# A change to a kernel

A Trainium2 kernel in raw Bass. Each change is traced through the code before it is run; then its result is given, and at the end why.

## The inputs

From the reference program:

~~~python
D_MODEL = 1024
BATCH = 1
SEQ = 1024
DEPTH = 1
D_MIX = D_MODEL
C_CONV = D_MIX // 4
C_POOL = D_MIX // 4
C_ATTN = D_MIX - C_CONV - C_POOL
DIFF_HEADS = 4
DIFF_HEAD_DIM = C_ATTN // (2 * DIFF_HEADS)
CONV_WIDTH = 31
POOL_WINDOWS = (2, 4, 8, 16)
POOL_GROUP = C_POOL // len(POOL_WINDOWS)
N_IN = 2 * C_CONV + C_POOL + 3 * C_ATTN
N_EXPERT_GROUPS = 4
EXPERTS_PER_GROUP = 4
N_EXPERTS = N_EXPERT_GROUPS * EXPERTS_PER_GROUP
D_EXPERT = D_MODEL // 4
MOE_TOP_K = 2
ATTN_BLOCK = 128
NORM_EPS = 1e-6
DEPTH_2 = 2
PLE_DIM = 256
EPS = 1e-6
MLA_HEADS = 4
MLA_Q_RANK = 384
MLA_KV_RANK = 256
MLA_NOPE = 128
MLA_ROPE = 64
MLA_V = 128
MLA_WIDTH = MLA_HEADS * MLA_V
ROPE_THETA = 10000.0
Q_BLOCK = 128
GLA_HEADS = 4
GLA_DK = 64
GLA_DV = 128
GLA_WIDTH = GLA_HEADS * GLA_DV
GLA_GATE_RANK = 16
GLA_TAU = 16.0
GLA_CHUNK = 64
D_MIX_2 = MLA_WIDTH + GLA_WIDTH
D_IN = sum(IN_SPLITS)
_drawn_inputs = setup_inputs
def setup_inputs(seed=0):
    out = dict(first_inputs(seed))
    for name, value in second_inputs(seed + 1).items():
        if name != "x":
            out[name + "_2"] = value
    return out
def setup_inputs(seed=0):
    import zlib
    import numpy as np
    out = dict(_drawn_inputs(seed))
    spreads = {}
    factors = {'conv_b': 3.333,
     'conv_ln_g': 4.686,
     'conv_ln_b': 5.549,
     'conv_pw_b': 3.004,
     'pool_scale': 4.021,
     'q_norm_g': 4.034,
     'k_norm_g': 3.552,
     'attn_sub_norm_g': 2.822,
     'router_g_b': 7.978,
     'router_e_b': 8.0,
     'ln_mix_2': 3.304,
     'mla_q_norm_2': 8.0,
     'mla_kv_norm_2': 8.0,
     'gla_b_gate_fwd_2': 4.463,
     'gla_b_gate_bwd_2': 4.271,
     'gla_out_norm_2': 6.697,
     'ple_norm_2': 8.0,
     'final_norm_2': 2.791}
    for name, (base, spread) in spreads.items():
        noise = np.random.default_rng([zlib.crc32(name.encode()), seed]).standard_normal(out[name].shape)
        drawn = base * np.exp(spread * noise) if base else spread * noise
        out[name] = __import__('jax').numpy.asarray(drawn.astype(out[name].dtype))
    for name, factor in factors.items():
        out[name] = (out[name] * factor).astype(out[name].dtype)
    return out
~~~

## The kernel

This version passes the check below. Parts that the changes do not touch are left out, as marked.

~~~python
from contextlib import ExitStack
import numpy as np
import concourse.bass as bass
from concourse import mybir
F32 = mybir.dt.float32
F32R = mybir.dt.float32r
I32 = mybir.dt.int32
U32 = mybir.dt.uint32
ALU = mybir.AluOpType
ACT = mybir.ActivationFunctionType
AX = mybir.AxisListType
ds = bass.ds
P = 128
S = 1024
D = 1024
NT = S // P
KD = D // P
HALF = 512
# ... lines 19 to 32 left out
C_CQ, C_CKV, C_KR, C_GA, C_GQ, C_GK, C_GV, C_LR, C_GG = 0, 384, 640, 704, 1216, 1472, 1728, 2240, 2272
# ... lines 34 to 37 left out
V_AG, V_FG, V_CB, V_LG, V_LB, V_PB, V_PS, V_QG, V_KG, V_SG, V_CW = 0, 8, 16, 18, 20, 22, 24, 26, 27, 28, 29
NV1 = V_CW + 2 * TAPS
L_MIX, L_PLE, L_QN, L_KVN, L_GB, L_GO = 0, 8, 16, 19, 21, 25
# ... lines 41 to 57 left out
class Chain:
    def __init__(self, eng, semaphore, base=0):
        self.eng, self.semaphore, self.base, self.n = eng, semaphore, base, 0
    def link(self, ins):
        self.n += 1
        ins.then_inc(self.semaphore, 1)
        self.eng.wait_ge(self.semaphore, self.base + self.n)
def settle(eng, semaphore):
    eng.sem_inc(semaphore, 1)
def accumulate(pe, o, pairs):
    last = len(pairs) - 1
    for i, (l, r) in enumerate(pairs):
        mm = pe.matmul(o, l, r, start=(i == 0), stop=(i == last))
    return mm
def accumulate_split(pe, o, parts, before=None):
    last = len(parts) - 1
    for i, (lh, ll, rh, rl) in enumerate(parts):
# ... lines 75 to 78 left out
        mm = pe.matmul(o, ll, rh, start=False, stop=(i == last))
    return mm
def program(nc, A, out):
    ctx = ExitStack()
    with ctx:
        def sb(name, shape, dt=F32):
            return ctx.enter_context(nc.sbuf_tensor(name, shape, dt))
        def sem(name):
            return ctx.enter_context(nc.semaphore(name))
        def sems(name, n):
            return [sem(f"{name}{i}") for i in range(n)]
# ... lines 90 to 92 left out
        MIX = sb("MIX", [P, KD, S])
        WF = sb("WF", [P, 4, KD, P])
        WT = sb("WT", [P, 2, KD, HALF])
        X = sb("X", [P, 10240])
        xn = sb("xn", [P, 2, D])
# ... lines 98 to 102 left out
        X_at = big + 3 * row + 4 * 4 * KD * P + 4 * 2 * KD * HALF
        WF_at, WT_at = big + 3 * row, big + 3 * row + 4 * 4 * KD * P
# ... lines 105 to 109 left out
        wu_hi = nc.alloc_sbuf_tensor_at("WU_hi", [P, 2, KD, P], F32R, offset=X_at + 4 * 9 * S)
        Hr = nc.alloc_sbuf_tensor_at("H_lo", [P, NT, KD, P], F32R, offset=big)
        cq_hi = nc.alloc_sbuf_tensor_at("CQ_hi", [P, 3, S], F32R, offset=WT_at)
        cq_lo = nc.alloc_sbuf_tensor_at("CQ_lo", [P, 3, S], F32R, offset=X_at)
        uq_hi = [nc.alloc_sbuf_tensor_at("UQa_hi", [P, 3, 2 * P], F32R, offset=WF_at + 4 * 3328),
                 nc.alloc_sbuf_tensor_at("UQb_hi", [P, 3, 2 * P], F32R, offset=X_at + 4 * 5 * S)]
        uq_lo = [nc.alloc_sbuf_tensor_at("UQa_lo", [P, 3, 2 * P], F32R, offset=WF_at + 4 * 2048),
                 nc.alloc_sbuf_tensor_at("UQb_lo", [P, 3, 2 * P], F32R, offset=WF_at)]
        PTr = [nc.alloc_sbuf_tensor_at("PTa", [P, 2, KD, 2 * P], F32R, offset=WT_at + 4 * 4 * S),
               nc.alloc_sbuf_tensor_at("PTb", [P, 2, KD, 2 * P], F32R, offset=X_at + 4 * 6 * S)]
        w1_hi = [(nc.alloc_sbuf_tensor_at("W1a_hi", [P, 4, HALF], F32R, offset=X_at + 4 * 8 * S),
# ... lines 121 to 126 stand in the diff
        vec2 = sb("vec2", [P, LAYERS + 1, NV2])
        vl = sb("vl", [P, NV2])
        kc = sb("kc", [P, NK])
        eps = sb("eps", [P, 1])
        mhalf = sb("mhalf", [P, 8])
        ss = sb("ss", [P, 8])
        rs = sb("rs", [P, 8])
        stat = sb("stat", [P, 64])
# ... lines 135 to 141 stand in the diff
        ps = ctx.enter_context(nc.psum_tensor("ps", [P, 8, HALF], F32))
        psf = ps[:, :, :].rearrange("p b n -> p (b n)")
        def bank(b, n=HALF, at=0):
            return ps[:, b, at:at + n]
        def quads(b):
            return ps[:, b, :].rearrange("p (c n) -> p c n", n=P)
# ... lines 148 to 154 left out
        WTf = WT[:, :, :, :].rearrange("p s k n -> p (s k n)")
        WFf = WF[:, :, :, :].rearrange("p s k n -> p (s k n)")
        def slot(flat, i, n=1):
            return flat[:, i * S:(i + n) * S]
# ... lines 159 to 175 left out
        on = xn[:, 0, 0:384].rearrange("p (b q) -> p b q", b=3)
# ... lines 177 to 229 left out
        q_dup = [slot(X, 0), slot(X, 1)]
        k_dup = [slot(X, 2), slot(X, 3)]
        cum, la, gt, q_in, sqg = (slot(X, i) for i in range(4, 9))
        wgs = small[:, :].rearrange("p (h n) -> p h n", h=4)
        refs, lasts, decay = (marks[:, 16 * i:16 * i + 16] for i in range(3))
        k_in = slot(WTf, 0)
        q_even, q_odd = slot(WTf, 2), slot(WTf, 3)
        kv = slot(WTf, 4, 2).rearrange("p (c v) -> p c v", c=NCH)
        st = slot(WTf, 6, 2).rearrange("p (c v) -> p c v", c=NCH)
        ks, Asum, Af, Ab = (MIX[:, i, :] for i in range(4))
        kv_pairs = kv.rearrange("p (t r) v -> p t r v", r=2)
# ... lines 241 to 247 stand in the diff
        c_q = [slot(X, i) for i in range(3)]
        c_kv = [slot(X, 3), slot(X, 4)]
        kr = slot(X, 5)
        sq_q = [slot(X, 6), slot(X, 7), slot(WTf, 0)]
        sq_kv = [xn[:, 1, :], slot(X, 8)]
        r_q, r_kv = slot(WTf, 4), slot(X, 6)
# ... lines 254 to 256 left out
        rot = WTf[0:64, 3 * S:3 * S + HALF]
        p_tok = slot(WFf, 0, 2).rearrange("p (t c) -> p t c", t=NT)
        wpp = slot(WFf, 2, 2).rearrange("p (c n) -> p c n", c=2)
        pT = slot(X, 4, 2).rearrange("p (c t) -> p c t", c=2)
        sgp = slot(WFf, 0).rearrange("p (b n) -> p b n", b=2)
        fgain = rope[:, :]
        krr = slot(X, 8)
# ... lines 264 to 270 stand in the diff
                UNITS += [("gv", h, C_GV + h * P, P), ("gg", h, C_GG + h * P, P)]
        UNITS += [("cq", i, C_CQ + i * P, P) for i in range(3)] + [("ckv", i, C_CKV + i * P, P) for i in range(2)]
# ... lines 273 to 279 stand in the diff
        STEPS = 4 * NT + 2
        for g in range(STEPS):
            if g // NT + 1 < 4 and g < 4 * NT:
                FILLS.append(("p", g // NT + 1, g % NT))
# ... lines 284 to 288 left out
        const_in, ag_in, idready = sem("const_in"), sem("ag_in"), sem("idready")
        n_ss, n_rs, n_xn = sem("n_ss"), sem("n_rs"), sem("n_xn")
        n_tp, n_ht = sem("n_tp"), sem("n_ht")
        pool_chain, dve_chain, act_chain = sem("pool_chain"), sem("dve_chain"), sem("act_chain")
        b_w, b_ready, b_evac = sems("b_w", 3), sem("b_ready"), sems("b_evac", 2)
        p_ready = sem("p_ready")
        c_w, c_ready, c_evac = sems("c_w", 2), sem("c_ready"), sem("c_evac")
        c_red, c_rs, c_qn, c_tp, c_tev = (sem(n) for n in ("c_red", "c_rs", "c_qn", "c_tp", "c_tev"))
        cv_dve, pool_d = sem("cv_dve"), sem("pool_d")
        pl_ready, pl_evac = sem("pl_ready"), sem("pl_evac")
        ln_pe, ln_dve, ln_act = sem("ln_pe"), sem("ln_dve"), sem("ln_act")
        pw_ready, pw_evac = sem("pw_ready"), sem("pw_evac")
        lam_e, padded = sem("lam_e"), sem("padded")
        pw_in = sem("pw_in")
        s_ready, s_max, s_neg, e_ready, a_ready, t_ready, at_evac, o_ready, o_cp, o_n, ot_ready, ot_evac = (
            sem(n) for n in ("s_ready", "s_max", "s_neg", "e_ready", "a_ready", "t_ready", "at_evac",
                             "o_ready", "o_cp", "o_n", "ot_ready", "ot_evac"))
        wo_w, wo_ready, wo_evac = sems("wo_w", 2), sem("wo_ready"), sem("wo_evac")
        xn_st = sems("xn_st", 2)
        rw_zero, rw_in, rt_ready, rt_cp, rt_tp = (
            sem(n) for n in ("rw_zero", "rw_in", "rt_ready", "rt_cp", "rt_tp"))
        rx, rx_done, rm_ready, rp_ready, slots_set, slots_init, slots_in, experts_set = (
            sem(n) for n in ("rx", "rx_done", "rm_ready", "rp_ready", "slots_set", "slots_init", "slots_in", "experts_set"))
        iotas = sem("iotas")
        m_wgu, m_wd, m_hg, m_sc = (sems(n, 2) for n in ("m_wgu", "m_wd", "m_hg", "m_sc"))
        m_tab, m_tok, m_dst = sem("m_tab"), sem("m_tok"), sem("m_dst")
        m_xt, m_ht, m_gu, m_sg, m_act, m_at, m_aT, m_dn, m_y = (
            sem(n) for n in ("m_xt", "m_ht", "m_gu", "m_sg", "m_act", "m_at", "m_aT", "m_dn", "m_y"))
        h_in = sem("h_in")
        comb = sem("comb")
# ... lines 319 to 324 stand in the diff
        C_DONE = 2 * NT
        cqh_ready, cql_ready, uqh_ready, uql_ready, pt_hi = c_red, c_rs, c_qn, c_tp, c_tev
        u_w, u_ready, u_evac = sems("u_w", 2), sem("u_ready"), sems("u_evac", 2)
        g_pe, g_act, g_dve = sem("g_pe"), sem("g_act"), sem("g_dve")
        GLA_STEPS = {g_pe: [("z", 0)], g_act: [("t", 0), ("e", 0)], g_dve: [("d", 0), ("k", 0), ("q", 0)]}
        for h in range(4):
            more = h < 3
            GLA_STEPS[g_pe] += [("a", h), ("kt", h), ("kv", h)] + [("z", h + 1)] * more + [("o", h), ("ms", h)]
            GLA_STEPS[g_act] += [("ks", h), ("kvc", h)] + [("t", h + 1), ("e", h + 1)] * more + [("sq", h), ("r", h)]
            GLA_STEPS[g_dve] += [("am", h), ("st", h)] + [("d", h + 1), ("k", h + 1), ("q", h + 1)] * more + [("done", h)]
# ... lines 335 to 338 left out
        l_ms, l_r, l_c = sem("l_ms"), sem("l_r"), sem("l_c")
        wh_ready, wl_ready, mx_hi, mx_lo = sem("wh_ready"), sem("wl_ready"), sem("mx_hi"), sem("mx_lo")
        uw, f_ready, f_evac = sems("uw", 2), sem("f_ready"), sems("f_evac", 2)
        a_s, a_neg, a_e, a_p, a_t, a_tev = sem("a_s"), sem("a_neg"), sem("a_e"), sem("a_p"), sems("a_t", 2), sems("a_tev", 2)
        p_in, p_tp, p_ev, pg_ready, pg_sg, pg_evac = sem("p_in"), sem("p_tp"), sem("p_ev"), sem("pg_ready"), sem("pg_sg"), sem("pg_evac")
        f_out, out_st = sem("f_out"), sem("out_st")
        settled = sem("settled")
        block = ctx.enter_context(nc.Block())
        def nt_act(act, N, t, ready, stored=None, squares=None, scale=True):
            if t < NT:
                act.wait_ge(*ready(t))
                if squares is None:
                    act.wait_ge(n_tp, N * NT + (t + 1))
                elif t >= 1:
                    act.wait_ge(n_ss, N * NT + t)
                act.activation(xn[:, t % 2, :] if squares is None else squares, H[:, t, :], ACT.Square, accum_out=ss[:, t:t + 1]).then_inc(n_ss, 1)
            if t >= 1 and scale:
                act.wait_ge(n_rs, N * NT + t)
                act.wait_ge(n_tp, N * NT + t)
                if stored is not None:
                    act.wait_ge(stored[(t - 1) % 2], 16 * ((t - 1) // 2) + 16)
                act.activation(xn[:, (t - 1) % 2, :], H[:, t - 1, :], ACT.Copy, scale=rs[:, t - 1:t]).then_inc(n_xn, 1)
        def nt_pool(pool, chain, N, scale=False):
            for t in range(NT):
# ... lines 363 to 366 left out
                if scale:
                    pool.wait_ge(n_rs, N * NT + t + 1)
                    pool.wait_ge(n_tp, N * NT + t + 1)
                    pool.tensor_scalar(xn[:, t % 2, :], H[:, t, :], rs[:, t:t + 1], None, ALU.mult).then_inc(n_xn, 1)
# ... lines 371 to 376 left out
        def nt_dve(dve, N, t, gain, to=HT):
# ... lines 378 to 449 left out
        def unit_evac(L, u, half):
            return L * NU + (u + 2)
# ... lines 452 to 459 left out
        def _(sp):
# ... lines 461 to 466 left out
            for u in range(6):
                c, kind = u // 3, u % 3
# ... lines 469 to 530 left out
            def load_gu(i, o):
                e, p = expert(i, o), o % 2
                wait_past(sp, m_gu, i * 2 + (o - 1))
                sp.dma_start(WT[:, p, :, 0:DE], A["w_gate"][0, ds(e, 1)].rearrange("a (k p) c -> p (a k) c", p=P)).then_inc(m_wgu[p], 16)
                sp.dma_start(WT[:, p, :, DE:2 * DE], A["w_up"][0, ds(e, 1)].rearrange("a (k p) c -> p (a k) c", p=P)).then_inc(m_wgu[p], 16)
            def load_d(i, o):
                e, p = expert(i, o), o % 2
                wait_past(sp, m_dn, i * 2 + (o - 1))
                sp.dma_start(wd[:, p, :, :], A["w_down"][0, ds(e, 1)].rearrange("a (k p) c -> p (a k) c", p=P)).then_inc(m_wd[p], 16)
# ... lines 540 to 556 left out
            def layer(L):
                win = A["w_in_2"][ds(L, 1)].rearrange("a (k p) c -> p (a k) c", p=P)
                def up_weights(h):
# ... lines 560 to 564 left out
                    sp.dma_start(ukv[s], A["w_ukv_2"][ds(L, 1), :, h * 256:h * 256 + 256].rearrange("a (k p) c -> p (a k) c", p=P)).then_inc(uw[s], 16)
                for u, (kind, i, c0, n) in enumerate(UNITS):
                    if u >= 2:
                        sp.wait_ge(u_ready, L * 2 * NU + 2 * (u - 1))
                        settle(sp, settled)
                    if u == 1:
                        for t in range(NT):
                            sp.wait_ge(h_in, L * NT + (t + 1))
                            settle(sp, settled)
                            sp.dma_start(h_dram[t * P:(t + 1) * P, :], H[:, t, :]).then_inc(h_st[2 * t // NT], 16)
                        sp.wait_ge(h_in, L * NT + NT)
                        settle(sp, settled)
# ... lines 577 to 591 stand in the diff
                    sp.wait_ge(f_ready, L * NF + FI[("p", h - 2, 7)] + 1)
                    up_weights(h)
                sp.wait_ge(f_ready, L * NF + FI[("p", 3, 7)] + 1)
                sp.dma_start(WT[:, 0, :, :], A["w_out_2"][ds(L, 1), :, 0:HALF].rearrange("a (k p) c -> p (a k) c", p=P)).then_inc(wo_w[0], 16)
                sp.wait_ge(f_ready, L * NF + FI[("v", 14, 0)] + 1)
                sp.dma_start(WT[:, 1, :, :], A["w_out_2"][ds(L, 1), :, HALF:D].rearrange("a (k p) c -> p (a k) c", p=P)).then_inc(wo_w[1], 16)
# ... lines 598 to 600 left out
                settle(sp, settled)
# ... lines 602 to 605 left out
                sp.dma_start(p_tok, A["p_2"][ds(L, 1), 0].rearrange("a (t p) c -> p (a t) c", p=P)).then_inc(p_in, 16)
                sp.dma_start(wpp, A["w_ple_proj_2"][ds(L, 1)].rearrange("a (k p) c -> p (a k) c", p=P)).then_inc(p_in, 16)
# ... lines 608 to 612 left out
            sp.dma_start(fgain, A["final_norm_2"].rearrange("(a d) -> a d", a=1).to_broadcast([P, D])).then_inc(row_in, 16)
# ... lines 614 to 618 left out
        def _(pool):
            chain = Chain(pool, pool_chain)
            chain.link(pool.memset(ident[:, :], 0.0))
            pool.affine_select(out=ident[:, :], in_=ident[:, :], pattern=[[-1, P]], compare_op=ALU.not_equal, fill=1.0,
                               base=0, channel_multiplier=1).then_inc(idready, 1)
            pool.memset(ones[:, :], 1.0).then_inc(idready, 1)
# ... lines 625 to 629 left out
            pool.affine_select(out=shared[:, 0:S], in_=shared[:, 0:S], pattern=[[-1, S]], compare_op=ALU.is_ge, fill=NEG,
                               base=S - P, channel_multiplier=1).then_inc(idready, 1)
# ... lines 632 to 640 left out
            for c in range(2):
# ... lines 642 to 649 left out
                for lo, ww in ((0, wA), (64, wB)):
# ... lines 651 to 655 left out
                    last = pool.tensor_tensor(pp[r, 2 * PADP:W0], ww[r, 2 * PADP:W0], pp[r, 2 * PADP:W0], ALU.subtract)
# ... lines 657 to 701 left out
            base = chain.n
            def gather(i, o):
# ... lines 704 to 706 left out
                pool.tensor_copy(tok_of[:, p, 0:1], tabs[:, ds(i * 2 + o, 1), 0:1].rearrange("p a c -> p (a c)")).then_inc(m_tok, 1)
# ... lines 708 to 713 left out
            def scatter(i, o):
# ... lines 715 to 717 left out
                pool.tensor_copy(dst_of[:, p, 0:1], tabs[:, ds(i * 2 + o, 1), 1:2].rearrange("p a c -> p (a c)")).then_inc(m_dst, 1)
# ... lines 719 to 728 left out
            for o in range(3):
                gather(0, o)
            experts(pool, expert_pool)
            pool.wait_ge(v2_in, 16 * 14)
# ... lines 733 to 739 stand in the diff
                    w, n = 1 - u % 2, UNITS[u][3]
                    pool.wait_ge(uh_ready, L * NU + (u + 1))
                    settle(pool, settled)
                    pool.tensor_tensor(WFr[:, w, :, 0:n], WF[:, w, :, 0:n], wu_hi[:, w, :, 0:n].bitcast(F32), ALU.subtract).then_inc(ul_ready, 1)
# ... lines 744 to 756 stand in the diff
                pool.wait_ge(*gla(L, "kt", 3))
                pool.wait_ge(ul_ready, L * NU + 16)
                settle(pool, settled)
                pool.tensor_copy(kr[64:P, :], kr0).then_inc(z_ready, 1)
                pool.wait_ge(z_ready, L * 5 + 3)
# ... lines 762 to 776 stand in the diff
            with nc.allow_non_contiguous_dma(reason="a gain, one value a partition"):
                act.dma_start(vec1[:, V_AG:V_AG + 8], A["attn_norm_g"][0].rearrange("(c p) -> p c", p=P)).then_inc(ag_in, 16)
            for t in range(NT):
                nt_act(act, 0, t, lambda t: (x_in[t], 16), squares=psf[:, 6 * HALF:8 * HALF], scale=False)
# ... lines 781 to 790 left out
            for c in range(2):
# ... lines 792 to 799 left out
                for half in range(2):
                    n = 6 * c + 4 + half
                    act.wait_ge(b_ready, n + 1)
                    act.activation(p_pad[:, c, PADP + half * HALF:PADP + (half + 1) * HALF], bank(n % 2), ACT.Copy).then_inc(b_evac[n % 2], 1)
                    if c == 0:
                        b_hi(act, 3 + half)
            act.drain().then_inc(p_ready, 4)
            act.wait_ge(lam_e, 1)
            act.activation(lam4[:, 2:4], lam4[:, 0:2], ACT.Exp).then_inc(lam_e, 1)
            for n in range(3 * NT):
                act.wait_ge(c_ready, n + 1)
                if n < 2 * NT:
# ... lines 812 to 815 left out
                    act.activation(xn[:, n % 2, 0:HALF], bank(n % 2), ACT.Square).then_inc(c_evac, 1)
                else:
                    act.activation(V1[:, n - 2 * NT, :], bank(n % 2), ACT.Copy).then_inc(c_evac, 1)
# ... lines 819 to 891 left out
            def expert_act(i, o):
                t = i * 2 + o
                if has(i, o - 1):
# ... lines 895 to 897 left out
                    act.activation(actT[:, p, :, :], quads(4)[:, 0:2, :], ACT.Copy).then_inc(m_aT, 1)
# ... lines 899 to 902 left out
                if has(i, o - 1):
                    act.wait_ge(m_dn, t)
                    wait_past(act, m_sc[p], i * 16 + 16 * ((o - 1) // 2))
                    act.activation(yb[:, p, :], psf[:, 6 * HALF:8 * HALF], ACT.Copy).then_inc(m_y, 1)
            experts(act, expert_act)
            for half in range(2):
                act.sem_inc(u_evac[half], 1)
                act.sem_inc(f_evac[half], 1)
            PER = 4 * 2 + 4 + 2
            def rows_hi(act, L, t):
                act.wait_ge(n_ht, ht_ready(L * 2 + 2, t + 1))
                ts = slice(t * P, (t + 1) * P)
                act.activation(HTr[:, :, ts], MIX[:, :, ts], ACT.Copy).then_inc(mx_hi, 1)
# ... lines 916 to 919 left out
            def layer(L):
                hc = Chain(act, act_chain, L * PER)
                def unit_hi(u):
                    w, n = 1 - u % 2, UNITS[u][3]
                    act.wait_ge(u_w[u % 2], L * 16 * W_LAYER[u % 2] + 16 * W_SOFAR[u])
                    act.activation(wu_hi[:, w, :, 0:n], WF[:, w, :, 0:n], ACT.Copy).then_inc(uh_ready, 1)
                act.wait_ge(vl_ready, L + 1)
                act.wait_ge(n_tp, L * 2 * NT + (3 * NT + 1))
# ... lines 928 to 932 left out
                def evac(kind, i, between=None):
                    u = UI[(kind, i)]
                    for half in range(2):
                        hs = slice(half * HALF, (half + 1) * HALF)
                        act.wait_ge(u_ready, L * 2 * NU + 2 * u + half + 1)
# ... lines 938 to 945 stand in the diff
                            dup, scale = (q_dup, 64 ** -0.5) if kind == "gq" else (k_dup, 1.0)
                            for h in range(2):
                                for r in range(2):
                                    o = act.activation(dup[h][64 * r:64 * r + 64, hs], ps[64 * h:64 * h + 64, half, :], ACT.Copy, scale=scale)
                        if kind == "gv":
                            o = act.activation(gv[i % 2][:, hs], bank(half), ACT.Copy)
                        if kind == "gg":
                            o = act.activation(MIX[:, 4 + i, hs], bank(half), ACT.Silu)
                        if kind == "ga":
                            o = act.activation(MIX[:, i, hs], bank(half), ACT.Silu)
                        if kind in ("cq", "ckv"):
                            if (kind, i) == ("cq", 0):
                                act.wait_ge(*gla(L, "q", 3))
                            if (kind, i) == ("ckv", 0):
                                act.wait_ge(hz_ready, L + 1)
                            if (kind, i) == ("ckv", 1):
                                act.wait_ge(*gla(L, "done", 3))
# ... lines 963 to 969 stand in the diff
                            between()
                    if kind == "gv":
                        for half in range(2):
                            act.wait_ge(v_tp, L * 8 + (2 * i + half + 1))
                            act.activation(gv[i % 2][:, half * HALF:(half + 1) * HALF], bank(half), ACT.Copy).then_inc(v_ev, 1)
                def gate(h):
# ... lines 976 to 978 left out
                    for half in range(2):
                        hs, bias = slice(half * HALF, (half + 1) * HALF), vl[:, L_GB + h:L_GB + h + 1]
# ... lines 981 to 984 left out
                    act.activation(gt, gt, ACT.Ln, bias=ones[:, 0:1]).then_inc(g_act, 1)
# ... lines 986 to 1014 left out
                def inv_rms(to, b, width, done):
                    for half in range(2):
                        o = act.activation(to[:, half * HALF:(half + 1) * HALF], bank(b + half), ACT.Ln, scale=1.0 / width, bias=eps[:, 0:1])
                    hc.link(o)
                    act.activation(to, to, ACT.Exp, scale=-0.5).then_inc(done, 1)
# ... lines 1020 to 1036 left out
                    if h < 3:
                        exps(h + 1)
                    square(h)
                    evac(*under[h][2], between=lambda: rms(h))
                evac("ckv", 1)
# ... lines 1042 to 1049 stand in the diff
                def up_hi(h):
                    act.wait_ge(uw[h % 2], L * 128 + 64 * (h // 2) + 64)
                    act.activation(uq_hi[h % 2][:, :, :], uq[h % 2], ACT.Copy).then_inc(uqh_ready, 1)
# ... lines 1053 to 1058 stand in the diff
                    kind, h, j = FILLS[f]
                    if kind != "p" or j in (2, 3):
                        return
                    act.wait_ge(f_ready, L * NF + f + 1)
                    to = HTr[:, 4 * (h % 2) + (0, 0, None, None, 2, 2, 3, 3)[j], (j % 2) * HALF:(j % 2 + 1) * HALF]
                    act.activation(to, bank(f % 2), ACT.Copy).then_inc(fh_ready, 1)
                def weights_hi(i, k):
# ... lines 1066 to 1068 left out
                    act.activation(w_hi[n][:, k, :], WT[:, n, k, :], ACT.Copy).then_inc(wh_ready, 1)
                def mix_hi(t):
                    ts = slice(t * P, (t + 1) * P)
                    act.activation(HTr[:, :, ts], MIX[:, :, ts], ACT.Copy).then_inc(mx_hi, 1)
# ... lines 1073 to 1078 left out
                for g in range(STEPS):
# ... lines 1080 to 1090 left out
                    if 1 <= g <= 4 * NT:
                        q = g - 1
                        G = q // 2
                        if G >= 2 and q % 2 == 0:
                            act.wait_ge(f_ready, L * NF + FI[("v", G - 2, 0)] + 1)
                        for i in range(2):
                            act.wait_ge(a_t[i], L * 4 * NT + q + 1)
                            act.activation(PTr[G % 2][:, 0, 4 * i:4 * i + 4, (q % 2) * P:(q % 2 + 1) * P], quads(6 + i), ACT.Copy).then_inc(pt_hi, 1)
# ... lines 1099 to 1144 left out
        def _(pe):
# ... lines 1146 to 1149 left out
            for u in range(6):
                pe.wait_ge(wl_ready, u + 1)
                for half in range(2):
                    n, hs = 2 * u + half, slice(half * HALF, (half + 1) * HALF)
# ... lines 1154 to 1201 left out
            for g in range(NB + 5):
                if g < NB:
# ... lines 1204 to 1207 left out
                    for j in range((W + HALF - 1) // HALF):
                        w = min(HALF, W - j * HALF)
                        for m in range(2):
                            r = slice(64 * m, 64 * m + 64)
                            mm = pe.matmul(bank(2 * m + j, w), qT[r, h, b * P:(b + 1) * P], kT[r, h, j * HALF:j * HALF + w], start=True, stop=True)
# ... lines 1213 to 1272 left out
            def gate_up(i, o, ks):
# ... lines 1274 to 1278 left out
                for k in ks:
                    mm = pe.matmul(bank(2 + p), hgT[:, p, k, :], WT[:, p, k, :], start=(k == 0), stop=(k == KD - 1))
# ... lines 1281 to 1288 left out
            def down(i, o):
# ... lines 1290 to 1293 left out
                for n in range(2):
                    mm = accumulate(pe, bank(6 + n), [(actT[:, p, k, :], wd[:, p, k, n * HALF:(n + 1) * HALF]) for k in range(2)])
                mm.then_inc(m_dn, 1)
# ... lines 1297 to 1311 left out
            def layer(L):
                def unit(kind, i, between=None):
                    u = UI[(kind, i)]
                    s = u % 2
                    w = 1 - s
                    if u == 0:
                        nt_pe(pe, L * 2 + 2, NT - 1)
                    pe.wait_ge(ul_ready, L * NU + (u + 1))
                    for half in range(2):
                        if u == 0:
                            pe.wait_ge(mx_lo, mx_at(L, 0, (half + 1) * NT // 2 - 1))
                        pe.wait_ge(u_evac[half], L * NU + u + 1)
                        if u >= 1 and UNITS[u - 1][0] == "gv":
                            pe.wait_ge(v_ev, L * 8 + (2 * UNITS[u - 1][1] + half + 1))
                        m, hs = UNITS[u][3], slice(half * HALF, (half + 1) * HALF)
                        mm = accumulate_split(pe, ps[0:m, half, :].rearrange("p (t n) -> p t n", t=4),
                                                  [(wu_hi[:, w, k, 0:m], WFr[:, w, k, 0:m], HTr[:, k, hs].rearrange("p (t n) -> p t n", t=4), Hr[:, 4 * half:4 * half + 4, k, :])
                                                   for k in range(KD)])
                        mm.then_inc(u_ready, 1)
                        if half == 0 and between is not None:
                            between()
                    if kind == "gv":
                        for half in range(2):
                            pe.wait_ge(u_evac[half], unit_evac(L, u, half))
                            for t in range(4):
                                at = (4 * half + t) * P
                                tp = pe.transpose(bank(half, P, t * P), gv[i % 2][:, at:at + P], ident[:, :])
# ... lines 1339 to 1352 stand in the diff
                    if h >= 1:
                        pe.wait_ge(*gla(L, "r", h - 1))
                    for t in range(NT):
                        ts = slice(t * P, (t + 1) * P)
                        for d in range(2):
                            r = slice(64 * d, 64 * d + 64)
                            mm = pe.matmul(bank(2 + 2 * d + t // 4, P, (t % 4) * P), k_in[r, ts], q_in[r, ts], start=True, stop=True)
                    mm.then_inc(g_pe, 1)
# ... lines 1361 to 1365 left out
                def states(h):
# ... lines 1367 to 1369 left out
                    for c in range(NCH):
                        t, par = c // 2, c % 2
                        r, ts = slice(64 * par, 64 * par + 64), slice(t * P, (t + 1) * P)
                        mm = pe.matmul(bank(2 + 2 * par + t // 4, P, (t % 4) * P), ks[r, ts], gv[h % 2][r, ts], start=True, stop=True)
                    mm.then_inc(g_pe, 1)
                def outputs(h):
                    pe.wait_ge(*gla(L, "st", h))
                    for t in range(NT):
                        ts = slice(t * P, (t + 1) * P)
                        mm = accumulate(pe, bank(6 + t // 4, P, (t % 4) * P), [(gv[h % 2][:, ts], Asum[:, ts]),
                                                                             (st[:, 2 * t, :], q_even[:, ts]), (st[:, 2 * t + 1, :], q_odd[:, ts])])
                    mm.then_inc(g_pe, 1)
                def squares(h):
                    pe.wait_ge(*gla(L, "sq", h))
                    for half in range(2):
                        mm = pe.matmul(bank(4 + half), ones[:, :], sqg[:, half * HALF:(half + 1) * HALF], start=True, stop=True)
                    mm.then_inc(g_pe, 1)
# ... lines 1387 to 1390 left out
                unit("gv", 0)
                unit("gg", 0)
                under = ((("gv", 1), ("gg", 1), ("gq", 1)), (("gk", 1), ("gv", 2), ("gg", 2)), (("gv", 3), ("gg", 3), ("cq", 0)), (("cq", 1), ("cq", 2), ("ckv", 0)))
                for h in range(4):
                    inner(h)
                    unit(*under[h][0])
                    states(h)
                    if h < 3:
                        gates(h + 1)
                    unit(*under[h][1])
# ... lines 1401 to 1415 stand in the diff
                def fill(f):
                    kind, h, j = FILLS[f]
                    pe.wait_ge(f_evac[f % 2], L * (NF // 2) + f // 2 + 1)
                    o = bank(f % 2)
                    if kind == "p":
                        s, hs = h % 2, slice((j % 2) * HALF, (j % 2 + 1) * HALF)
# ... lines 1422 to 1424 left out
                        if j < 4:
                            cs = slice((j // 2) * P, (j // 2 + 1) * P)
                            mm = accumulate_split(pe, o, [(uq_hi[s][:, k, cs], uq_lo[s][:, k, cs], cq_hi[:, k, hs], cq_lo[:, k, hs]) for k in range(3)])
                        elif j < 6:
                            mm = accumulate(pe, o, [(ukv[s][:, k, 0:P], c_kv[k][:, hs]) for k in range(2)])
                        else:
                            for t in range(4):
                                ts = slice((4 * (j % 2) + t) * P, (4 * (j % 2) + t + 1) * P)
                                mm = accumulate(pe, bank(f % 2, P, t * P), [(c_kv[k][:, ts], ukv[s][:, k, P:2 * P]) for k in range(2)])
                    else:
                        G = h
# ... lines 1436 to 1442 left out
                        mm = accumulate_split(pe, bank(f % 2, 2 * P), [(HTr[:, s + 3, k * P:(k + 1) * P], Hlo[:, s + 1, k * P:(k + 1) * P], PTr[G % 2][:, 0, k, :], PTr[G % 2][:, 1, k, :])
                                                                       for k in range(KD)])
                    mm.then_inc(f_ready, 1)
# ... lines 1446 to 1451 left out
                for g in range(STEPS):
                    if g < 4 * NT:
# ... lines 1454 to 1460 left out
                        for half in range(2):
                            hs = slice(half * HALF, (half + 1) * HALF)
# ... lines 1463 to 1468 left out
                            mm = pe.matmul(o, HTr[:, s + 1, qs], kr_lo[:, hs], start=False, stop=True)
# ... lines 1470 to 1525 left out
        def _(dve):
# ... lines 1527 to 1577 left out
            for n in range(2 * NT + 2):
# ... lines 1579 to 1597 left out
                if n >= 2:
                    q = n - 2
                    dve.wait_ge(c_tp, q + 1)
                    to, gc = (qT, V_QG) if q < NT else (kT, V_KG)
# ... lines 1602 to 1604 left out
            for half in range(2):
                hs = slice(half * HALF, (half + 1) * HALF)
# ... lines 1607 to 1610 left out
            for half in range(2):
                hs = slice(half * HALF, (half + 1) * HALF)
# ... lines 1613 to 1786 left out
            base = chain.n
            PER = 166
            def layer(L):
                hc = Chain(dve, dve_chain, L * (PER or 0) + base)
# ... lines 1791 to 1819 left out
                def products(h):
                    dve.wait_ge(*gla(L, "e", h))
                    dve.wait_ge(z_ready, L * 5 + 1)
                    for half in range(2):
                        dve.wait_ge(u_evac[half], unit_evac(L, UI[("gk", h // 2)], half))
# ... lines 1825 to 1859 left out
                def finish(h):
                    dve.wait_ge(*gla(L, "r", h))
                    for half in range(2):
                        dve.wait_ge(u_evac[half], unit_evac(L, UI[("gg", h)], half))
                    for half in range(2):
                        hs = slice(half * HALF, (half + 1) * HALF)
                        o = dve.tensor_tensor(sqg[:, hs], bank(6 + half), sqg[:, hs], ALU.mult)
                    hc.link(o)
                    dve.scalar_tensor_tensor(out=MIX[:, 4 + h, :], in0=sqg, scalar=vl[:, L_GO:L_GO + 1], in1=MIX[:, 4 + h, :], op0=ALU.mult, op1=ALU.mult).then_inc(g_dve, 1)
                def rotate(to, src, hs, tmp):
                    dve.tensor_tensor(tmp, src[64:P, :], rope[64:P, hs], ALU.mult)
# ... lines 1871 to 1877 stand in the diff
                for h in range(4):
                    causal(h)
                    scan_states(h)
                    if h < 3:
# ... lines 1882 to 1884 left out
                for j, (lat, g0, r) in enumerate(((c_q, L_QN, r_q), (c_kv, L_KVN, r_kv))):
                    dve.wait_ge(l_r, L * 2 + j + 1)
# ... lines 1887 to 1889 left out
                for i in range(3):
                    dve.wait_ge(cqh_ready, C_DONE + L * 3 + i + 1)
                    dve.tensor_tensor(cq_lo[:, i, :], c_q[i], cq_hi[:, i, :].bitcast(F32), ALU.subtract).then_inc(cql_ready, 1)
                def fill(f):
                    kind, h, j = FILLS[f]
                    dve.wait_ge(f_ready, L * NF + f + 1)
                    s, hs = 4 * (h % 2), slice((j % 2) * HALF, (j % 2 + 1) * HALF)
                    if kind == "p" and j not in (2, 3):
                        hi, lo = ((0, 0), None, (2, 2), (3, 1))[j // 2]
                        dve.wait_ge(fh_ready, fill_hi(L, h, j))
                        dve.tensor_tensor(Hlo[:, s + lo, hs], bank(f % 2), HTr[:, s + hi, hs].bitcast(F32), ALU.subtract).then_inc(f_evac[f % 2], 1)
# ... lines 1901 to 1909 left out
                    else:
                        mm = MIX[:, h // 4, (h % 4) * 2 * P:(h % 4 + 1) * 2 * P]
                        o = dve.tensor_tensor(mm, bank(f % 2, 2 * P), mm, ALU.mult)
                    o.then_inc(f_evac[f % 2], 1)
                def weights_lo(i, k):
                    n = i % 2
                    dve.wait_ge(wh_ready, L * 4 * KD + W_1 + (i * KD + k + 1))
                    dve.tensor_tensor(WTr[:, n, k, :], WT[:, n, k, :], w_hi[n][:, k, :].bitcast(F32), ALU.subtract).then_inc(wl_ready, 1)
                def mix_lo(j, t):
                    dve.wait_ge(mx_hi, mx_at(L, 1 + j, t))
                    ts = slice(t * P, (t + 1) * P)
                    dve.tensor_tensor(MIXr[:, :, ts], MIX[:, :, ts], HTr[:, :, ts].bitcast(F32), ALU.subtract).then_inc(mx_lo, 1)
                dve.wait_ge(z_ready, L * 5 + 4)
                dve.tensor_tensor(kr_lo, kr, kr_hi.bitcast(F32), ALU.subtract).then_inc(z_ready, 1)
# ... lines 1924 to 1926 left out
                for g in range(STEPS):
# ... lines 1928 to 1942 left out
                    if 1 <= g <= 4 * NT:
                        q = g - 1
                        G = q // 2
                        for i in range(2):
                            to = PTr[G % 2][:, :, 4 * i:4 * i + 4, (q % 2) * P:(q % 2 + 1) * P]
# ... lines 1948 to 2000 left out
def kernel(**inputs):
# ... lines 2002 to 2004 left out
    arrays, A = {}, {}
    for name, a in list(inputs.items()) + [("kc", shape_constants())]:
        a = np.ascontiguousarray(a)
        arrays["in_" + name] = a
        A[name] = nc.dram_tensor("in_" + name, a.shape, mybir.dt.from_np(a.dtype), kind="ExternalInput").ap()
# ... lines 2010 to 2012 left out
~~~

## The check

Each version is built for the chip and then run in the instruction-level simulator with its race detector on. The run must end, and the outputs must be finite and agree with the reference within bounds. A version can fail by a data race, a semaphore race, a deadlock, NaN or inf, wrong values, a read of memory that it has not written, or a refusal by the build. The simulator fills memory that was never written with NaN and refuses most reads of bytes that still belong to an earlier tile. The race detector takes semaphore waits and drains, with what follows from them, as order. Queue order serves between TensorE's matmuls and transposes, except in the row-tile case below; on another engine it does not order a compute instruction's write after an earlier compute instruction's read, whatever the distance. It also counts as data races, when nothing orders them, two engines on one PSUM bank and 32-partition quadrant, reads included; two matmuls from different row tiles of one tiling mode into one bank and quadrant; and two Pool instructions in which different Q7 cores both read or both write the same 16 partitions, the cores being counted from each operand's start partition. A wait on an engine's compute instruction covers its earlier compute instructions. Most reads of SBUF or PSUM bytes last written under another tensor's name are refused, padding included.

## Change 1, to the kernel above

~~~diff
--- before.py
+++ after.py
@@ -121,6 +121,8 @@
                   nc.alloc_sbuf_tensor_at("W1d_hi", [P, 4, HALF], F32R, offset=X_at)), None]
         w1_hi[1] = (nc.alloc_sbuf_tensor_at("W1b_hi", [P, 6, HALF], F32R, offset=WF_at + 4 * KD * P),
                     nc.alloc_sbuf_tensor_at("W1c_hi", [P, 2, HALF], F32R, offset=X_at + 4 * 5 * S))
+        lr_rows = nc.alloc_sbuf_tensor_at("LR", [P, S], F32R, offset=WT_at + 4 * S)
+        wg_hi_tmp = nc.alloc_sbuf_tensor_at("WG_hi", [P, HALF], F32R, offset=X_at + 4 * 4 * S)
         ident = sb("ident", [P, P])
         ones = sb("ones", [P, P])
         vec1 = sb("vec1", [P, NV1])
@@ -135,7 +137,10 @@
         rope_w = sb("rope", [P, S + PADP])
         rope = rope_w[:, 0:S]
         shared = sb("shared", [P, 1280])
+        small_at = -(-nc.sbuf_base // 32) * 32
         small = sb("small", [P, 512])
+        assert nc.sbuf_base == small_at + 4 * 512
+        wg_rows = nc.alloc_sbuf_tensor_at("WG", [P, 4, P], F32R, offset=small_at)
         lamt = small[:, 0:4 * DH].rearrange("p (i d) -> p i d", i=4)
         pwb = small[:, 256:512].rearrange("p (c n) -> p c n", c=2)
         marks = sb("marks", [P, 48])
@@ -241,7 +246,6 @@
         Hlo = Hr[:, :, :, :].rearrange("p t k n -> p t (k n)")
         kr_hi, kr_lo = Hlo[:, 3, :], Hlo[:, 7, :]
         gv = [slot(WFf, 2), slot(WFf, 3)]
-        lrz = xn[:, 1, :]
         reset = shared[:, 0:S]
         mask_f, mask_b = shared[:, S:S + P], shared[:, S + P:S + 2 * P]
         y_tok = [[slot(X, t) for t in range(NT)], [slot(WTf, t) for t in range(NT)]]
@@ -264,7 +268,7 @@
         kr0 = xn[64:P, 1, :]
         pos_i = X[:, 7 * S:8 * S].bitcast(I32)
         ang, turns = slot(X, 8), slot(X, 9)
-        UNITS = [("kl", 0, C_KR, 96)]
+        UNITS = [("kl", 0, C_KR, P)]
         for pair in range(2):
             UNITS += [("gq", pair, C_GQ + pair * P, P), ("gk", pair, C_GK + pair * P, P)]
             for h in (2 * pair, 2 * pair + 1):
@@ -273,7 +277,7 @@
         UNITS += [("ga", i, C_GA + i * P, P) for i in range(4)]
         NU = len(UNITS)
         UI = {(k, i): u for u, (k, i, _, _) in enumerate(UNITS)}
-        W_DMAS = [2 if k == "kl" else 1 for k, _, _, _ in UNITS]
+        W_DMAS = [3 if k == "kl" else 1 for k, _, _, _ in UNITS]
         W_SOFAR = [sum(W_DMAS[v] for v in range(u % 2, u + 1, 2)) for u in range(NU)]
         W_LAYER = [sum(W_DMAS[s::2]) for s in range(2)]
         FILLS = [("p", 0, j) for j in range(8)]
@@ -319,6 +323,7 @@
         v2_in, vl_ready, row_in, rope_set = (
             sem(n) for n in ("v2_in", "vl_ready", "row_in", "rope_set"))
         z_ready, lz_ready, hz_ready, wg_in, kr_done = (sem(n) for n in ("z_ready", "lz_ready", "hz_ready", "wg_in", "kr_done"))
+        lr_hi, sq_sum = sem("lr_hi"), sem("sq_sum")
         uh_ready, ul_ready = sem("uh_ready"), sem("ul_ready")
         v_tp, v_ev = sem("v_tp"), sem("v_ev")
         h_st, fh_ready = sems("h_st", 2), sem("fh_ready")
@@ -577,15 +582,16 @@
                     if (kind, i) == ("ga", 0):
                         up_weights(0)
                     if kind == "kl":
-                        for to, c, m in ((0, C_KR, 64), (64, C_LR, 32)):
+                        for to, c, m in ((0, C_KR, 64), (64, C_LR, 32), (96, C_LR, 32)):
                             sp.dma_start(WF[:, 1 - u % 2, :, to:to + m], win[:, :, c:c + m]).then_inc(u_w[u % 2], 16)
                     else:
                         sp.dma_start(WF[:, 1 - u % 2, :, 0:n], win[:, :, c0:c0 + n]).then_inc(u_w[u % 2], 16)
                     if u == 1:
                         sp.wait_ge(z_ready, L * 5 + 1)
-                        for r, name in ((0, "gla_w_gate_fwd_2"), (1, "gla_w_gate_bwd_2")):
-                            sp.dma_start(wgs[16 * r:16 * r + 16, :, 64 * r:64 * r + 64],
-                                         A[name][ds(L, 1)].rearrange("a r (h d) -> r (a h) d", h=4)).then_inc(wg_in, 16)
+                        for to in (32, 64, 96):
+                            for r, name in ((0, "gla_w_gate_fwd_2"), (1, "gla_w_gate_bwd_2")):
+                                sp.dma_start(wgs[to + 16 * r:to + 16 * r + 16, :, 64 * r:64 * r + 64],
+                                             A[name][ds(L, 1)].rearrange("a r (h d) -> r (a h) d", h=4)).then_inc(wg_in, 16)
                 sp.wait_ge(u_ready, L * 2 * NU + 2 * NU)
                 up_weights(1)
                 for h in (2, 3):
@@ -733,7 +739,7 @@
             nt_pool(pool, chain, 2)
             base = chain.n
             def layer(L):
-                hc = Chain(pool, pool_chain, L * 2 * NT + base)
+                hc = Chain(pool, pool_chain, L * (2 * NT + 1) + base)
                 pool.wait_ge(h_in, L * NT + NT)
                 pool.tensor_copy(vl[:, :], vec2[:, ds(L, 1), :].rearrange("p a n -> p (a n)")).then_inc(vl_ready, 1)
                 def unit_lo(u):
@@ -744,13 +750,16 @@
                 unit_lo(0)
                 pool.memset(wgs, 0.0)
                 pool.memset(WT[:, 0, 4:KD, :], 0.0).then_inc(z_ready, 1)
-                pool.wait_ge(n_tp, L * 2 * NT + (3 * NT + 2))
-                settle(pool, settled)
-                pool.memset(lrz[0:64, :], 0.0).then_inc(lz_ready, 1)
+                pool.memset(slot(WTf, 1)[0:32, :], 0.0).then_inc(lz_ready, 1)
                 unit_lo(1)
                 pool.wait_ge(mx_lo, mx_at(L, 0, NT - 1))
                 settle(pool, settled)
                 pool.memset(MIX[:, 2:4, :], 0.0).then_inc(z_ready, 1)
+                pool.wait_ge(wg_in, L * 96 + 96)
+                settle(pool, settled)
+                pool.tensor_copy(wg_rows[0:96, :, :], wgs[0:96, :, :])
+                hc.link(pool.tensor_copy(wg_hi_tmp[96:P, :], small[96:P, :]))
+                pool.tensor_tensor(wg_rows[96:P, :, :].rearrange("p h n -> p (h n)"), small[96:P, :], wg_hi_tmp[96:P, :].bitcast(F32), ALU.subtract).then_inc(lz_ready, 1)
                 for u in range(2, 16):
                     unit_lo(u)
                 pool.wait_ge(kr_done, L + 1)
@@ -762,15 +771,26 @@
                 settle(pool, settled)
                 pool.tensor_copy(kr[0:64, :], kr0).then_inc(hz_ready, 1)
                 pool.wait_ge(hz_ready, L + 1)
+                def add_squares(to, more, i):
+                    for half in range(2):
+                        pool.wait_ge(u_evac[half], unit_evac(L, UI[("cq", i)] if i < 3 else UI[("ckv", 1)], half))
+                    if i == 2:
+                        pool.wait_ge(sq_sum, L * 3 + 1)
+                    settle(pool, settled)
+                    pool.tensor_tensor(to, to, more, ALU.add).then_inc(sq_sum, 1)
                 for u in range(16, NU):
                     unit_lo(u)
+                    if u < 18:
+                        add_squares(sq_q[0], sq_q[u - 15], u - 15)
+                    if u == 19:
+                        add_squares(sq_kv[0], sq_kv[1], 3)
                 for h in range(4):
                     pool.wait_ge(uqh_ready, C_DONE + L * 4 + h + 1)
                     settle(pool, settled)
                     pool.tensor_tensor(uq_lo[h % 2][:, :, :], uq[h % 2], uq_hi[h % 2][:, :, :].bitcast(F32), ALU.subtract).then_inc(uql_ready, 1)
                 nt_pool(pool, hc, L * 2 + 3)
                 nt_pool(pool, hc, L * 2 + 4)
-                assert hc.n == 2 * NT
+                assert hc.n == 2 * NT + 1
             layers(pool, layer)
         @block.scalar
         def _(act):
@@ -938,8 +958,8 @@
                         if kind == "kl":
                             for to, at, m in ((0, 0, 64), (64, 32, 32), (96, 0, 32)):
                                 act.activation(krr[to:to + m, hs], ps[at:at + m, half, :], ACT.Copy)
-                            act.wait_ge(lz_ready, L + 1)
-                            o = act.activation(lrz[0:32, hs], ps[64:96, half, :], ACT.Copy)
+                            act.wait_ge(lz_ready, L * 2 + 1)
+                            act.activation(lr_rows[64:P, hs], ps[64:P, half, :], ACT.Copy).then_inc(lr_hi, 1)
                         if kind in ("gq", "gk"):
                             if i == 1:
                                 act.wait_ge(*gla(L, "q", 1))
@@ -963,7 +983,8 @@
                             to, sq = (c_q, sq_q) if kind == "cq" else (c_kv, sq_kv)
                             act.activation(to[i][:, hs], bank(half), ACT.Copy)
                             o = act.activation(sq[i][:, hs], bank(half), ACT.Square)
-                        o.then_inc(u_evac[half], 1)
+                        if kind != "kl":
+                            o.then_inc(u_evac[half], 1)
                         if 1 <= u < NU - 1 and half == 0:
                             unit_hi(u + 1)
                         if half == 0 and between is not None:
@@ -1042,8 +1063,6 @@
                 act.wait_ge(l_ms, L * 2 + 1)
                 inv_rms(r_q, 2, 384, l_r)
                 evac("ga", 0)
-                act.wait_ge(l_ms, L * 2 + 2)
-                inv_rms(r_kv, 6, 256, l_r)
                 def latent_hi(i):
                     act.wait_ge(l_c, L * 2 + 1)
                     act.activation(cq_hi[:, i, :], c_q[i], ACT.Copy).then_inc(cqh_ready, 1)
@@ -1053,6 +1072,9 @@
                 up_hi(0)
                 for i in range(1, 4):
                     evac("ga", i, between=lambda: latent_hi(i - 1))
+                    if i == 1:
+                        act.wait_ge(l_ms, L * 2 + 2)
+                        inv_rms(r_kv, 6, 256, l_r)
                 act.activation(kr_hi, kr, ACT.Copy).then_inc(z_ready, 1)
                 assert hc.n == PER, hc.n
                 def fill(f):
@@ -1339,14 +1361,14 @@
                             tp.then_inc(v_tp, 1)
                 def gates(h):
                     if h == 0:
-                        pe.wait_ge(wg_in, L * 32 + 32)
+                        pe.wait_ge(lz_ready, L * 2 + 2)
                         pe.wait_ge(kr_done, L + 1)
                         for half in range(2):
                             pe.wait_ge(u_evac[half], unit_evac(L, 0, half))
                     else:
                         pe.wait_ge(*gla(L, "kvc", h - 1))
                     for half in range(2):
-                        mm = pe.matmul(bank(2 + half), wgs[:, h, :], lrz[:, half * HALF:(half + 1) * HALF], start=True, stop=True)
+                        mm = pe.matmul(bank(2 + half), wg_rows[:, h, :], lr_rows[:, half * HALF:(half + 1) * HALF], start=True, stop=True)
                     mm.then_inc(g_pe, 1)
                 def inner(h):
                     pe.wait_ge(*gla(L, "k", h))
@@ -1401,15 +1423,18 @@
                     outputs(h)
                     unit(*under[h][2], between=lambda: squares(h))
                 unit("ckv", 1)
+                pe.wait_ge(sq_sum, L * 3 + 2)
                 for half in range(2):
-                    accumulate(pe, bank(2 + half), [(ones[:, :], q[:, half * HALF:(half + 1) * HALF]) for q in sq_q])
-                pe.drain().then_inc(l_ms, 1)
+                    mm = pe.matmul(bank(2 + half), ones[:, :], sq_q[0][:, half * HALF:(half + 1) * HALF], start=True, stop=True)
+                mm.then_inc(l_ms, 1)
                 unit("ga", 0)
+                unit("ga", 1)
                 pe.wait_ge(*gla(L, "done", 3))
+                pe.wait_ge(sq_sum, L * 3 + 3)
                 for half in range(2):
-                    accumulate(pe, bank(6 + half), [(ones[:, :], q[:, half * HALF:(half + 1) * HALF]) for q in sq_kv])
-                pe.drain().then_inc(l_ms, 1)
-                for i in range(1, 4):
+                    mm = pe.matmul(bank(6 + half), ones[:, :], sq_kv[0][:, half * HALF:(half + 1) * HALF], start=True, stop=True)
+                mm.then_inc(l_ms, 1)
+                for i in range(2, 4):
                     unit("ga", i)
                 for half in range(2):
                     pe.wait_ge(u_evac[half], unit_evac(L, NU - 1, half))
@@ -1871,7 +1896,9 @@
                     hc.link(dve.tensor_tensor(to, src[0:64, :], rope[0:64, hs], ALU.mult))
                     return dve.tensor_tensor(to, to, tmp, ALU.add)
                 for half in range(2):
-                    dve.wait_ge(u_evac[half], unit_evac(L, 0, half))
+                    hs = slice(half * HALF, (half + 1) * HALF)
+                    dve.wait_ge(lr_hi, L * 2 + half + 1)
+                    dve.tensor_tensor(lr_rows[32:64, hs], ps[64:96, half, :], lr_rows[64:96, hs].bitcast(F32), ALU.subtract).then_inc(u_evac[half], 1)
                 rotate(kr0, krr, slice(0, S), q_in[64:P, :]).then_inc(kr_done, 1)
                 gate(0)
                 products(0)
~~~

### Trace

1. Hunks in order.
- New aliases: `lr_rows` ("LR", F32R, WT_at+4096 B, the bytes of `slot(WTf, 1)`); `wg_hi_tmp` ("WG_hi", X slot 4, the bytes of `cum`).
- `wg_rows` ("WG", F32R) aliases `small`.
- `lrz` is removed.
- The "kl" unit widens from 96 to 128 columns; `W_DMAS` goes 2 to 3.
- New semaphores `lr_hi`, `sq_sum`.
- SP: a third kl DMA; six gate DMAs into `wgs` rows 32..127, `wg_in` 96 a layer.
- Pool: one more chain link; memset of `slot(WTf, 1)[0:32]`; hi/lo split into `wg_rows`; `add_squares`.
- ACT: kl copy into `lr_rows[64:P]`, raising `lr_hi` in place of `u_evac`; `inv_rms(r_kv)` moves later.
- PE: `gates` waits on `lz_ready` and reads `wg_rows`, `lr_rows`; the square sums are single matmuls behind `sq_sum`.
- DVE: low part into `lr_rows[32:64]`, raising `u_evac`.

2. Counts. UNITS: kl=0, gq0=1, gk0=2, gv0=3, gg0=4, gv1=5, gg1=6, gq1=7, gk1=8, gv2..gg3=9..12, cq=13..15, ckv=16,17, ga=18..21; NU=22. `lz_ready` gets two increments a layer: the memset (L*2+1, ACT waits) and the subtract (L*2+2, PE waits). Both come from Pool in order. `wg_in` 6×16=96 matches `L * 96 + 96`, a wait on the full count. The Pool chain has 2*NT+1 links, matching stride and assert. `u_evac[half]` still gets one increment for unit 0, now from DVE. Can ACT's increment for unit 1 meet the unit 0 wait? PE starts unit 1 only after `pe.wait_ge(u_evac[half], L * NU + u + 1)` = 2 for L=0, which needs DVE's increment, so the order is fixed.

3. The gate arithmetic. PSUM rows 64:96 and 96:128 both hold the low-rank projection. LR rows: 0:32 zero, 32:64 lo, 64:96 hi, 96:128 hi. WG rows: 0:32 zero, 32:64 hi, 64:96 hi, 96:128 lo. The sum is w_hi·lr_lo + w_hi·lr_hi + w_lo·lr_hi, the usual split. DMA rows: to=32 gives 32:48 and 48:64; to=96 gives 96:112 and 112:128; columns 0:64 forward, 64:128 backward, the rest zero from `pool.memset(wgs, 0.0)`, ordered before the DMAs by `z_ready` L*5+1. The values are consistent.

4. Who writes `lr_rows` under the name "LR" before PE reads it? The read is `lr_rows[:, half * HALF:(half + 1) * HALF]`, all 128 partitions.
- Rows 64:128: `act.activation(lr_rows[64:P, hs], ...)`, name LR.
- Rows 32:64: `dve.tensor_tensor(lr_rows[32:64, hs], ...)`, name LR.
- Rows 0:32: `pool.memset(slot(WTf, 1)[0:32, :], 0.0)`. `WTf` is a view of `WT`, so these bytes are last written under the name WT.
The offset agrees: slot 1 starts at element S of WT, byte 4*S, the `WT_at + 4 * S` of LR. No other line of the diff writes `lr_rows[0:32]`, and the name is new, so no omitted line can. The check refuses most reads of bytes last written under another tensor's name. The first `gates(0)` matmul of layer 0 reads rows 0:32 of LR and meets this on every schedule. The old `lrz` was zeroed and read under one name, `xn`.

5. `wg_rows` under "WG": rows 0:96 come from `pool.tensor_copy(wg_rows[0:96, :, :], wgs[0:96, :, :])`, rows 96:128 from the subtract. Every row is written as WG, zero rows included, unlike LR. The reads of `small` follow the memset and DMAs under `small`; in layer 1 `pool.memset(wgs, 0.0)` rewrites all rows under `small` first. `wg_hi_tmp[96:P]` is written and read as WG_hi with `hc.link` between. Both copies are in place on the same partitions, element for element.

6. Pool neighbours, cores counted from each operand's start partition. The copy on rows 0:96 uses cores 0..5, the copy on rows 96:128 cores 0,1; no wait lies between, but their partitions are disjoint. The link after the second covers both before the subtract. Earlier: `pool.memset(WT[:, 0, 4:KD, :], 0.0)` and the new memset of rows 0:32 both start at partition 0, same cores on the same partitions, and bytes 2048..4095 against 1024..2047 elements. `memset(MIX[:, 2:4, :])` writes rows 96:112 with core 6; then come the `wg_in` wait, and later the WG_hi copy writes rows 96:112 with core 0. Is the MIX memset waited on? It raises `z_ready` to L*5+2; no printed Pool wait for that value precedes the copy, and SP's DMAs wait only for L*5+1. These are different tensors, so whether the rule fires depends on the detector counting partitions alone. `unit_lo(1)` also writes all partitions; its wait is not printed either. This is a possible race that would precede step 4.

7. The memset of WT slot 1 against earlier readers of WT: `unit_lo(0)` waits on `uh_ready`, the same order that protects the neighbouring WT memset; it follows ACT's `vl_ready` wait and so `h_in`. Completion of unit_lo(0) is separate memory. Some of the earlier readers of WT slot 1 are in omitted lines.

8. PSUM in the kl unit. ACT reads `ps[0:64]`, `ps[32:64]`, `ps[0:32]`, then `ps[64:P]` of bank `half` and raises `lr_hi`. DVE reads `ps[64:96, half]` after `lr_hi` ≥ half+1; for half 0 ACT is then on bank 1. ACT next touches bank 0 after `u_ready` of unit 1, which follows DVE's `u_evac`. The wait on `lr_hi` covers the `krr` copies, so `rotate` keeps its order after the removed `u_evac` wait. The DVE instruction has one PSUM and one SBUF input, so the two-SBUF-input quadrant rule is not met; its output starts at 32 with 32 partitions.

9. The dropped Pool wait on `n_tp` guarded `xn[:, 1, :]`; `kr0` still lives there. DVE writes it after `lr_hi`, which follows `u_ready` of unit 0 and so the last `nt_pe` transposes, a wait covering earlier PE work.

10. `wg_hi_tmp` against `cum`. DVE's first write of `cum` is in `gate(0)`, omitted; it belongs behind the ("z",0), ("t",0) steps, which follow `lz_ready` L*2+2. The lines are left out.

11. `add_squares`. u=16: i=1, waits `u_evac` L*22+16 (cq1, u=14), adds sq_q[1]. u=17: i=2, waits cq2 (17) and `sq_sum` 1, adds sq_q[2] = `k_in` slot. u=19: waits ckv1 (19), adds sq_kv. PE waits `sq_sum` 2 after unit 17 and 3 after unit 19. Is there a cycle? `unit_lo(17)` precedes the second add; `unit_lo(19)` needs `unit_hi(19)` from `evac("ga", 0)`, which follows `l_ms` 1; all of these precede. `inv_rms(r_kv)` after `evac("ga", 1)` waits `l_ms` 2, and PE needs nothing later from ACT. `r_kv` overwrites sq_q[0] after PE's read, covered by `l_ms`. No deadlock appears.

12. Weighing. Counts, PSUM and arithmetic close. Step 6 leaves a possible Pool-core race that rests on how the rule is applied. Step 4 is certain on every schedule: the first gate matmul reads LR rows 0:32 last written as WT. The forecast is a refused read in `gates(0)` of layer 0.

Verdict before the run: it reads memory that it has not written, or goes out of bounds (chance of passing: 10 in 100).

### Result

The version failed with a data race.

~~~text
RaceCondition: Serialization hazard (Pool instruction with Q7 core 6 reading SBUF partitions 96-111 then Pool instruction with Q7 core 0 reading SBUF partitions 96-111): the earlier instruction is Pool instruction #387 and engine Pool is only synchronized with Pool instructions through #385 when the current instruction issues; two Q7 cores both reading, or both writing, the same 16 SBUF partitions at the same time can corrupt data and hang the Pool engine (seen on trn2 hardware). Make the Pool engine wait for the earlier instruction's completion before it issues the current one.
Earlier instruction:
I-1759 :  PL TensorTensor out=[dt.float32r@WF_lo_52_set:[[4096, 128], [1, 1024]]] in=[dt.float32@WF_set:[[4096, 128], [1, 1024]], dt.float32@WU_hi_58_set:[[2048, 128], [1, 1024]]] op=AluOpType.subtract  update:S[ul_ready]++1
Current instruction:
I-1776 :  PL TensorCopy out=[dt.float32r@WG_hi_73_set+49152:[[512, 32], [1, 512]]] in=[dt.float32@small_set+49152:[[512, 32], [1, 512]]]  update:S[pool_chain]++1
~~~

## Trying a fix

Step 6 reached the place: `unit_lo(1)`, #387, reads `WF` partitions 96-111 on core 6; I-1776, `small[96:P]`, reads them on core 0. Pool is synchronized only through #385. A link on the rows 0:96 copy supplies the wait and covers the MIX memset. After the subtract, `unit_lo(2)` needs one too.

~~~diff
--- before.py
+++ after.py
@@ -740,5 +740,5 @@
             base = chain.n
             def layer(L):
-                hc = Chain(pool, pool_chain, L * (2 * NT + 1) + base)
+                hc = Chain(pool, pool_chain, L * (2 * NT + 2) + base)
                 pool.wait_ge(h_in, L * NT + NT)
                 pool.tensor_copy(vl[:, :], vec2[:, ds(L, 1), :].rearrange("p a n -> p (a n)")).then_inc(vl_ready, 1)
@@ -751,5 +751,6 @@
                 pool.memset(wgs, 0.0)
                 pool.memset(WT[:, 0, 4:KD, :], 0.0).then_inc(z_ready, 1)
-                pool.memset(slot(WTf, 1)[0:32, :], 0.0).then_inc(lz_ready, 1)
+                pool.wait_ge(z_ready, L * 5 + 1)
+                pool.tensor_copy(lr_rows[0:32, :], slot(WTf, 2)[0:32, :]).then_inc(lz_ready, 1)
                 unit_lo(1)
                 pool.wait_ge(mx_lo, mx_at(L, 0, NT - 1))
@@ -758,7 +759,8 @@
                 pool.wait_ge(wg_in, L * 96 + 96)
                 settle(pool, settled)
-                pool.tensor_copy(wg_rows[0:96, :, :], wgs[0:96, :, :])
+                hc.link(pool.tensor_copy(wg_rows[0:96, :, :], wgs[0:96, :, :]))
                 hc.link(pool.tensor_copy(wg_hi_tmp[96:P, :], small[96:P, :]))
                 pool.tensor_tensor(wg_rows[96:P, :, :].rearrange("p h n -> p (h n)"), small[96:P, :], wg_hi_tmp[96:P, :].bitcast(F32), ALU.subtract).then_inc(lz_ready, 1)
+                pool.wait_ge(lz_ready, L * 2 + 2)
                 for u in range(2, 16):
                     unit_lo(u)
@@ -791,5 +793,5 @@
                 nt_pool(pool, hc, L * 2 + 3)
                 nt_pool(pool, hc, L * 2 + 4)
-                assert hc.n == 2 * NT + 1
+                assert hc.n == 2 * NT + 2
             layers(pool, layer)
         @block.scalar
~~~

Both changes of core mapping now have completion waits, and stride and assert count two extra links. Step 4's name fault is mended too: `LR` rows 0:32 are copied from the zeroed WT slot 2 behind `z_ready`; `products(0)` overwrites that slot only after PE's `lz_ready` wait. Neither wait closes a cycle visible in printed lines. Left-out users of `cum` or WT slot 1 could still race, and a hidden fault may follow, but a pass is more likely. Chance of passing: 73 in 100.

The patched version passed the check.

The pass confirms the link as cure of the reported hazard; on a chip the patched version was not run. The `lz_ready` wait before `unit_lo(2)` and the copy into `lr_rows[0:32]` were not tested alone, so neither is proven needed. That `products(0)` writes WT slot 2 late rests partly on left-out lines. Given up is overlap between Pool's neighbouring operations; the hi/lo split stays.

## Why change 1 failed

The check's rule decides: with no wait or drain that covers the earlier of two Pool instructions, different Q7 cores may not both read the same 16 partitions, cores counted from each operand's start, whatever the tensors. In the kernel before the change, the first printed Pool operand after `unit_lo(1)` with another start is in the `kr[64:P, :]` copy, which has `pool.wait_ge(ul_ready, L * NU + 16)` before it. The message reports corruption and hangs on trn2.

The trace in hindsight. Step 6 reached the place and left it open: "whether the rule fires depends on the detector counting partitions alone". The check's wording names only cores and partitions, so it applies across tensors. The step compared writes and left `unit_lo(1)` at "its wait is not printed either", yet every Pool line of `layer` from the `unit_lo(1)` call to the copy is printed and none waits on `ul_ready`; the reads were never compared.

Step 12 then ranked the race as merely possible, though `gates(0)` waits for `lz_ready` L*2+2 and so comes after the copy in every order. The failing run stopped at the race, and the patched version writes the rows under LR, so no run shows the refusal that step 4 forecast. No step visited the subtract on rows 96:128 against `unit_lo(2)`, likely a like race that no run tested alone.

Small errors: step 6's 2048..4095 are elements, not bytes; in step 5 the `wg_hi_tmp` copy is not in place, going from `small` to X slot 4.

To carry over. When a change adds a Pool instruction, compare its reads with the reads, and its writes with the writes, of every Pool instruction before and after it whose operands start at another partition, unless a wait or drain between them covers the earlier one. Count the cores from each operand's start, whatever tensors they name. Rank faults by the waits that fix their order.
